# A change to a kernel

A Trainium2 kernel in raw Bass. Each change is traced through the code before it is run; then its result is given, and at the end why.

## The inputs

From the reference program:

~~~python
D_MODEL = 1024
BATCH = 1
SEQ = 1024
DEPTH = 1
CHUNK = 64
EPS = 1e-6
ATTN_HEADS = 16
ATTN_KV_HEADS = 4
Q_PER_KV = ATTN_HEADS // ATTN_KV_HEADS
HEAD_DIM = 64
ATTN_WIDTH = ATTN_HEADS * HEAD_DIM
KV_WIDTH = ATTN_KV_HEADS * HEAD_DIM
WINDOW = 128
WINDOW_CHUNKS = (WINDOW + CHUNK - 1) // CHUNK
BAND = WINDOW_CHUNKS * CHUNK
ROPE_THETA = 10000.0
SSD_EXPAND = 2
SSD_WIDTH = SSD_EXPAND * D_MODEL
SSD_HEAD_DIM = 64
SSD_HEADS = SSD_WIDTH // SSD_HEAD_DIM
SSD_GROUPS = 4
HEADS_PER_GROUP = SSD_HEADS // SSD_GROUPS
SSD_STATE = 128
CONV_WIDTH = 4
CONV_CHANNELS = SSD_WIDTH + 2 * SSD_GROUPS * SSD_STATE
IN_SIZES = (ATTN_WIDTH, KV_WIDTH, KV_WIDTH, ATTN_WIDTH, SSD_WIDTH, CONV_CHANNELS, SSD_HEADS, 2 * D_MODEL)
IN_WIDTH = 2 * ATTN_WIDTH + 2 * KV_WIDTH + SSD_WIDTH + CONV_CHANNELS + SSD_HEADS + 2 * D_MODEL
kernel_name = "hybrid_swa_sink_ssd_gated_merge"
_drawn_inputs = setup_inputs
def setup_inputs(seed: int = 0) -> dict:
    key = jax.random.key(seed)
    ks = jax.random.split(key, 20)
    f32 = jnp.float32
    x = jax.random.normal(ks[0], (BATCH, SEQ, D_MODEL), f32)
    norm_gain = 1.0 + 0.02 * jax.random.normal(ks[1], (DEPTH, D_MODEL), f32)
    w_in = jax.random.normal(ks[2], (DEPTH, D_MODEL, IN_WIDTH), f32) * D_MODEL ** -0.5
    b_gate = 0.02 * jax.random.normal(ks[3], (DEPTH, 2 * D_MODEL), f32)
    q_norm_gain = 1.0 + 0.02 * jax.random.normal(ks[4], (DEPTH, HEAD_DIM), f32)
    k_norm_gain = 1.0 + 0.02 * jax.random.normal(ks[5], (DEPTH, HEAD_DIM), f32)
    attn_sinks = 0.5 * jax.random.normal(ks[6], (DEPTH, ATTN_HEADS), f32)
    w_attn_proj = jax.random.normal(ks[7], (DEPTH, ATTN_WIDTH, D_MODEL), f32) * ATTN_WIDTH ** -0.5
    conv_w = jax.random.normal(ks[8], (DEPTH, CONV_WIDTH, CONV_CHANNELS), f32) * CONV_WIDTH ** -0.5
    conv_b = 0.02 * jax.random.normal(ks[9], (DEPTH, CONV_CHANNELS), f32)
    dt0 = jnp.exp(jax.random.uniform(ks[10], (DEPTH, SSD_HEADS), f32, np.log(1e-3), np.log(1e-1)))
    dt_bias = dt0 + jnp.log(-jnp.expm1(-dt0))
    a_log = jnp.log(jax.random.uniform(ks[11], (DEPTH, SSD_HEADS), f32, 1.0, 16.0))
    d_skip = 1.0 + 0.1 * jax.random.normal(ks[12], (DEPTH, SSD_HEADS), f32)
    ssd_norm_gain = 1.0 + 0.02 * jax.random.normal(ks[13], (DEPTH, SSD_WIDTH), f32)
    w_ssd_proj = jax.random.normal(ks[14], (DEPTH, SSD_WIDTH, D_MODEL), f32) * SSD_WIDTH ** -0.5
    w_out = jax.random.normal(ks[15], (DEPTH, D_MODEL, D_MODEL), f32) * D_MODEL ** -0.5
    return {"x": x, "norm_gain": norm_gain, "w_in": w_in, "b_gate": b_gate,
            "q_norm_gain": q_norm_gain, "k_norm_gain": k_norm_gain, "attn_sinks": attn_sinks,
            "w_attn_proj": w_attn_proj, "conv_w": conv_w, "conv_b": conv_b, "dt_bias": dt_bias,
            "a_log": a_log, "d_skip": d_skip, "ssd_norm_gain": ssd_norm_gain,
            "w_ssd_proj": w_ssd_proj, "w_out": w_out}
def setup_inputs(seed=0):
    import zlib
    import numpy as np
    out = dict(_drawn_inputs(seed))
    spreads = {}
    factors = {'norm_gain': 3.531,
     'b_gate': 8.0,
     'q_norm_gain': 8.0,
     'k_norm_gain': 8.0,
     'attn_sinks': 8.0,
     'conv_b': 14.408,
     'ssd_norm_gain': 29.4,
     'd_skip': 8.0}
    for name, (base, spread) in spreads.items():
        noise = np.random.default_rng([zlib.crc32(name.encode()), seed]).standard_normal(out[name].shape)
        drawn = base * np.exp(spread * noise) if base else spread * noise
        out[name] = __import__('jax').numpy.asarray(drawn.astype(out[name].dtype))
    for name, factor in factors.items():
        out[name] = (out[name] * factor).astype(out[name].dtype)
    return out
~~~

## The kernel

This version passes the check below. Parts that the changes do not touch are left out, as marked.

~~~python
import concourse.bass as bass
from concourse import mybir
from contextlib import ExitStack
P = 128
T = 1024
DM = 1024
NT = T // P
NK = DM // P
HALF = T // 2
CH = 64
HD = 64
NH = 16
NKV = 4
GROUPS = 4
HG = 8
NHS = GROUPS * HG
V0, K0, Q0, X0U, Z0 = 1, 3, 5, 13, 37
B2, B3, UNITS = 45, 77, 109
# ... lines 19 to 31 left out
class Chain:
    def __init__(self, eng, sem):
        self.eng, self.sem, self.n = eng, sem, 0
    def link(self, ins):
        ins.then_inc(self.sem, 1)
        self.n = self.n + 1
        self.eng.wait_ge(self.sem, self.n)
# ... lines 39 to 46 left out
def build(nc, a, out):
    f32, f32r = mybir.dt.float32, mybir.dt.float32r
    ALU, ACT, AX = mybir.AluOpType, mybir.ActivationFunctionType, mybir.AxisListType
    ds = bass.ds
    def dram(name, shape):
        return nc.dram_tensor(name, shape, f32, kind=SCRATCH).ap()
    q_d = dram("q_d", (8, P, T))
    k_d = dram("k_d", (2, P, CH + T))
    v_d = dram("v_d", (CH + T, NKV * HD))
# ... lines 56 to 63 left out
    with root:
        def sbuf(ctx, name, shape, dt=f32):
            return ctx.enter_context(nc.sbuf_tensor("sb_" + name, shape, dt))
        def sems(ctx, *names):
            return [ctx.enter_context(nc.semaphore(n)) for n in names]
# ... lines 69 to 84 left out
        X0 = sbuf(root, "X0", [P, 2, NK, T], f32r)
        def flat(ap):
            return ap.rearrange("p a b -> p (a b)")
        def matmuls(bank, slot, act, half):
            for k in range(NK):
                for wp, ap in ((0, 0), (0, 1), (1, 0)):
                    last = nc.tensor.matmul(bank, whl[:, slot, wp, k, :],
                                            act[:, ap, k, half * HALF:(half + 1) * HALF],
                                            start=(k == 0 and wp == 0 and ap == 0),
                                            stop=(k == NK - 1 and wp == 1))
            return last
# ... lines 96 to 99 left out
        w_in = sems(root, "w_in0", "w_in1")
        w_hi, w_lo, unit_done = sems(root, "w_hi", "w_lo", "unit_done")
        def load_w(sp, u, c, at):
            if u >= 2:
                sp.wait_ge(w_hi, at * c + (u - 1))
                sp.wait_ge(w_lo, at * c + (u - 1))
            src = a["w_units"][ds(at * c + u, 1)] if c else a["w_units"][u:u + 1]
            sp.dma_start(wst[:, u % 2].rearrange("p k c -> p (k c)"), src.rearrange("a p c -> (a p) c")).then_inc(w_in[u % 2], 16)
        def high(act, u, c, at):
            act.wait_ge(w_in[u % 2], at * (8 * c) + 16 * (u // 2 + 1))
            if u >= 2:
                act.wait_ge(unit_done, at * (2 * c) + 2 * (u - 1))
            split_high(u % 2).then_inc(w_hi, 1)
        def low(pool, u, c, at):
            pool.wait_ge(w_hi, at * c + (u + 1))
            split_low(u % 2).then_inc(w_lo, 1)
        with ExitStack() as ctx:
            cst1 = sbuf(ctx, "cst1", [P, NCONST - BLOCK1_CONSTS])
            const_tiles.append((BLOCK1_CONSTS, cst1))
            xrow = sbuf(ctx, "xrow", [P, NT, DM])
            gain = sbuf(ctx, "gain", [P, DM])
            cos = sbuf(ctx, "cos", [P, T])
            sin = sbuf(ctx, "sin", [P, T])
            staged = xrow
            res = sbuf(ctx, "res", [P, 2, T])
            cv = sbuf(ctx, "cv", [P, 2, T])
            gq = sbuf(ctx, "gq", [P, 2, T])
            sq = sbuf(ctx, "sq", [P, 2, T])
            ssx = sbuf(ctx, "ssx", [P, 2, NT])
            small = sbuf(ctx, "small", [P, 6, NT, NHS])
            neg_a = sbuf(ctx, "neg_a", [P, NHS])
            csT = sbuf(ctx, "csT", [NHS, T])
            zpad = sbuf(ctx, "zpad", [P, 256])
            F = ctx.enter_context(nc.psum_tensor("F1", [P, 4, 512], f32))
            M = ctx.enter_context(nc.psum_tensor("M1", [P, 4, 512], f32))
            (consts_in, gain_in, rope_in, x_sq, x_rt, xn_ready, xt_done, x_hi, x_lo, dve_step, dt_staged, dtT_done,
             dt_z, dt_e, dt_w, dt_l, dA_ready, cs_done, cs_a, v_staged, vT_done, v_ready, pads_set, pads_in,
             csT_done, csT_ready, cs_stored, gq_ready, rope_done, kss_done, k_rt, ssq_done, conv_done, silu_done,
             qst_rt, z_taken) = sems(
                ctx, "consts_in", "gain_in", "rope_in", "x_sq", "x_rt", "xn_ready", "xt_done", "x_hi", "x_lo",
                "dve_step", "dt_staged", "dtT_done", "dt_z", "dt_e", "dt_w", "dt_l", "dA_ready", "cs_done", "cs_a",
                "v_staged", "vT_done", "v_ready", "pads_set", "pads_in", "csT_done", "csT_ready", "cs_stored",
                "gq_ready", "rope_done", "kss_done", "k_rt", "ssq_done", "conv_done", "silu_done", "qst_rt",
                "z_taken")
            x_in = sems(ctx, *[f"x_in{i}" for i in range(NT)])
            pair_free = sems(ctx, "pair_free0", "pair_free1")
# ... lines 146 to 162 stand in the diff
                pool.wait_ge(pads_set, 1)
                for kt in range(2):
                    pool.dma_start(k_d[kt, :, 0:CH], zpad[:, 0:CH]).then_inc(pads_in, 16)
                pool.dma_start(v_d[0:CH, :], zpad[0:CH, :]).then_inc(pads_in, 16)
                low(pool, 0, 0, 0)
                with nc.gpsimd.Fori(0, (B2 + 1) // 2) as i:
                    for n in range(2):
                        low(pool, 1 + n, 2, i)
                pool.wait_ge(pads_in, 48)
            @block.scalar
            def _(act):
# ... lines 174 to 199 stand in the diff
                nc.scalar.activation(staged[0:NHS, 0, :], pair(0)[0:NHS, :], ACT.Copy).then_inc(pair_free[0], 1)
                high(act, 2, 0, 0)
                def stage_v(u):
                    act.wait_ge(unit_done, 2 * u + 2)
                    nc.scalar.activation(staged[:, u, :], pair(u % 2), ACT.Copy).then_inc(pair_free[u % 2], 1)
                    high(act, u + 2, 0, 0)
                def v_out(u, b):
                    act.wait_ge(vT_done, u)
                    nc.scalar.activation(res[:, u % 2, :], flat(M[:, b:b + 2, :]), ACT.Copy).then_inc(v_ready, 1)
                    act.wait_ge(v_ready, u)
                    act.dma_start(v_d[CH:, (u - V0) * P:(u - V0 + 1) * P].rearrange("(t p) c -> p t c", p=P),
                                  res[:, u % 2, :].rearrange("p (t c) -> p t c", t=NT)).then_inc(stored[u % 2], 16)
                stage_v(V0)
# ... lines 213 to 216 left out
                stage_v(V0 + 1)
                v_out(V0, 2)
# ... lines 219 to 222 left out
                v_out(V0 + 1, 0)
                act.wait_ge(csT_done, 1)
                nc.scalar.activation(csT[:, :], M[0:NHS, 2:4, :].rearrange("p b c -> p (b c)"), ACT.Copy).then_inc(csT_ready, 1)
                act.wait_ge(csT_ready, 1)
                act.dma_start(cs_d[:, :], csT[:, :]).then_inc(cs_stored, 16)
                def gain_and_square(p, g, done):
                    for h in range(2):
                        act.wait_ge(unit_done, done + h)
                        to = slice(h * HALF, (h + 1) * HALF)
                        nc.scalar.activation(gq[:, p, to], F[:, 2 * p + h, :], ACT.Identity, scale=C(g)).then_inc(gq_ready, 1)
                        last = nc.scalar.activation(sq[:, p, to], F[:, 2 * p + h, :], ACT.Square)
                    last.then_inc(pair_free[p], 1)
                for u in (K0, K0 + 1):
                    gain_and_square(u % 2, "k_gain", 2 * u + 1)
                    high(act, u + 2, 0, 0)
                for u in (K0, K0 + 1):
                    act.wait_ge(kss_done, u - K0 + 1)
# ... lines 240 to 256 stand in the diff
                                     bias=eps[:], scale=1.0 / HD).then_inc(qst_rt, 1)
                with nc.scalar.Fori(0, NX // 2) as i:
                    for s in range(2):
                        p = (X0U + s) % 2
                        high(act, X0U + s + 2, 2, i)
                        act.wait_ge(conv_done, i * 2 + (s + 1))
                        act.wait_ge(stored[p], i * 16 + 16 * ((X0U + s - 1) // 2))
                        nc.scalar.activation(res[:, p, :], cv[:, p, :], ACT.Silu, bias=C("conv_b")[:, ds(i * 2 + s, 1)]).then_inc(silu_done, 1)
                        act.wait_ge(silu_done, i * 2 + (s + 3))
                        act.dma_start(x_d[ds(i * 2 + s, 1), :, :], res[:, p, :]).then_inc(stored[p], 16)
                with nc.scalar.Fori(0, 4) as i:
                    for s in range(2):
                        p = (Z0 + s) % 2
                        act.wait_ge(unit_done, i * 4 + (2 * (Z0 + s) + 2))
                        act.wait_ge(stored[p], i * 16 + 16 * ((Z0 + s - 1) // 2))
                        nc.scalar.activation(res[:, p, :], pair(p), ACT.Silu).then_inc(z_taken, 1)
                        high(act, Z0 + s + 2, 2, i)
                        act.wait_ge(z_taken, i * 2 + (s + 1))
                        act.sem_inc(pair_free[p], 1)
                        act.dma_start(z_d[ds(i * 2 + s, 1), :, :], res[:, p, :]).then_inc(stored[p], 16)
                for p in range(2):
                    act.wait_ge(stored[p], 16 * 22)
                act.wait_ge(cs_stored, 16)
            @block.vector
            def _(dve):
                ch = Chain(dve, dve_step)
# ... lines 283 to 291 stand in the diff
                    dve.wait_ge(x_rt, i + 1)
                    ch.link(nc.vector.reciprocal(ssx[:, 1, i:i + 1], ssx[:, 0, i:i + 1]))
                    nc.vector.scalar_tensor_tensor(xrow[:, i, :], xrow[:, i, :], ssx[:, 1, i:i + 1], gain[:],
                                                   ALU.mult, ALU.mult).then_inc(xn_ready, 1)
                    if i >= 1:
                        x_low(i - 1)
                x_low(NT - 1)
                z, e, w, d, ln, t5 = (small[:, n] for n in range(6))
                def per_tile(name):
                    return C(name).unsqueeze(1).to_broadcast([P, NT, NHS])
                dve.wait_ge(dtT_done, 1)
                dve.wait_ge(consts_in, 32)
                ch.link(nc.vector.tensor_tensor(z, M[:, 0, 0:NT * NHS].rearrange("p (t h) -> p t h", t=NT), per_tile("dt_bias"), ALU.add))
                nc.vector.scalar_tensor_tensor(e, z, -1.0, z, ALU.mult, ALU.min).then_inc(dt_z, 1)
                dve.wait_ge(dt_e, 1)
                ch.link(nc.vector.tensor_scalar(w, e, 1.0, None, ALU.add))
                dve.sem_inc(dt_w, 1)
                ch.link(nc.vector.tensor_scalar(d, w, 1.0, None, ALU.subtract))
                ch.link(nc.vector.tensor_scalar(t5, d, 0.0, None, ALU.is_equal))
                ch.link(nc.vector.tensor_tensor(d, d, t5, ALU.add))
                ch.link(nc.vector.reciprocal(d, d))
                ch.link(nc.vector.tensor_tensor(d, d, e, ALU.mult))
                dve.wait_ge(dt_l, 1)
                ch.link(nc.vector.tensor_tensor(ln, ln, d, ALU.mult))
                ch.link(nc.vector.tensor_tensor(t5, t5, e, ALU.mult))
                ch.link(nc.vector.tensor_tensor(ln, ln, t5, ALU.add))
                ch.link(nc.vector.scalar_tensor_tensor(dt_sb, z, 0.0, ln, ALU.max, ALU.add))
                ch.link(nc.vector.tensor_scalar(neg_a[:], neg_a[:], -1.0, None, ALU.mult))
                nc.vector.tensor_tensor(z, dt_sb, neg_a[:].unsqueeze(1).to_broadcast([P, NT, NHS]), ALU.mult).then_inc(dA_ready, 1)
                dve.wait_ge(cs_done, 1)
                ch.link(nc.vector.tensor_copy(cs_sb, M[:, 0, 0:NT * NHS].rearrange("p (t h) -> p t h", t=NT)))
                ch.link(nc.vector.tensor_copy(z, M[:, 1, 0:NT * NHS].rearrange("p (t h) -> p t h", t=NT)))
                nc.vector.tensor_tensor(t5, z, cs_sb, ALU.subtract).then_inc(cs_a, 1)
                def rotate(p, gq_count, slot_stored, norm=None, steps=4):
                    dve.wait_ge(gq_ready, gq_count)
                    for b in (0, 64):
                        for src, dst in ((b, b + 32), (b + 32, b)):
                            sw = nc.vector.tensor_tensor(cv[dst:dst + 32, p, :], gq[src:src + 32, p, :], sin[src:src + 32, :], ALU.mult)
                    ch.link(sw)
                    dve.wait_ge(stored[p], slot_stored)
                    ch.link(nc.vector.tensor_tensor(res[:, p, :], gq[:, p, :], cos[:], ALU.mult))
                    last = nc.vector.tensor_tensor(res[:, p, :], res[:, p, :], cv[:, p, :], ALU.add)
                    if norm is None:
                        last.then_inc(rope_done, 1)
                    else:
                        ch.link(last)
                dve.wait_ge(rope_in, 32)
                for u in (K0, K0 + 1):
                    rotate(u % 2, 2 * (u - K0 + 1), 16 * ((u - 1) // 2), norm=True)
                for u in (K0, K0 + 1):
                    dve.wait_ge(k_rt, u - K0 + 1)
                    ch.link(nc.vector.reciprocal(sq[:, u % 2, :], sq[:, u % 2, :]))
                    nc.vector.tensor_tensor(res[:, u % 2, :], res[:, u % 2, :], sq[:, u % 2, :], ALU.mult).then_inc(rope_done, 1)
                for i in ch.loop(nc.vector.Fori, 4, 4):
                    for s in range(2):
                        rotate((Q0 + s) % 2, i * 4 + (2 * s + 6), i * 16 + 16 * ((Q0 + s - 1) // 2))
                dve.wait_ge(qst_rt, 1)
                ch.link(nc.vector.reciprocal(rq_sb[:], rq_sb[:]))
                nc.vector.tensor_scalar(rq_sb[:], rq_sb[:], HD ** -0.5, None, ALU.mult)
                cw = C("conv_w").rearrange("p (n k) -> p n k", k=4)
                for i in ch.loop(nc.vector.Fori, NX // 2, 6):
                    for s in range(2):
                        p = (X0U + s) % 2
                        acc, raw = cv[:, p, :], pair(p)
                        def tap(k):
                            return cw[:, ds(i * 2 + s, 1), k:k + 1].rearrange("p a b -> p (a b)")
                        dve.wait_ge(unit_done, i * 4 + (2 * (X0U + s) + 2))
                        dve.wait_ge(silu_done, i * 2 + s + 1)
                        ch.link(nc.vector.tensor_scalar(acc, raw, tap(3), None, ALU.mult))
                        for back in (1, 2, 3):
                            ins = nc.vector.scalar_tensor_tensor(acc[:, back:], raw[:, 0:T - back], tap(3 - back), acc[:, back:], ALU.mult, ALU.add)
                            if back < 3:
                                ch.link(ins)
                        ins.then_inc(conv_done, 1)
                        dve.wait_ge(conv_done, i * 2 + (s + 1))
                        dve.sem_inc(pair_free[p], 1)
            @block.tensor
            def _(pe):
                pe.sem_inc(ssq_done, 2)
# ... lines 371 to 382 stand in the diff
                    if free is not None:
                        pe.wait_ge(pair_free[p], free)
                    for h in range(2):
                        matmuls(F[:, 2 * p + h, :], p, X0, h).then_inc(unit_done, 1)
                def v_rows(u, b):
                    pe.wait_ge(pair_free[u % 2], u // 2 + 1)
                    for t in range(NT):
                        last = nc.tensor.transpose(M[:, b + t // 4, (t % 4) * P:(t % 4 + 1) * P],
# ... lines 391 to 398 stand in the diff
                last.then_inc(dtT_done, 1)
                unit(0, V0 + 2, 1)
                v_rows(V0, 2)
                pe.wait_ge(dA_ready, 1)
                dA = small[:, 0].rearrange("p t h -> p (t h)")
                nc.tensor.matmul(M[:, 0, 0:NT * NHS], C("tri"), dA, start=True, stop=True)
                nc.tensor.matmul(M[:, 1, 0:NT * NHS], C("ones"), dA, start=True, stop=True).then_inc(cs_done, 1)
                unit(1, K0 + 1, 1)
                pe.wait_ge(cs_a, 1)
                v_rows(V0 + 1, 0)
                pe.wait_ge(v_ready, 1)
                for t in range(NT):
                    last = nc.tensor.transpose(M[0:NHS, 2 + t // 4, (t % 4) * P:(t % 4 + 1) * P], cs_sb[:, t, :], C("ident"))
                last.then_inc(csT_done, 1)
                unit(0, K0 + 2, 2)
                pe.wait_ge(v_ready, 2)
                pe.wait_ge(csT_ready, 1)
                for u in (K0, K0 + 1):
                    pe.wait_ge(pair_free[u % 2], u // 2 + 1)
                    for h in range(2):
                        last = nc.tensor.matmul(M[:, 2 * (u - K0) + h, :], C("head_ones"), sq[:, u % 2, h * HALF:(h + 1) * HALF], start=True, stop=True)
                    last.then_inc(kss_done, 1)
                with nc.tensor.Fori(0, 4) as i:
                    for s in range(2):
                        unit((Q0 + s) % 2, i * 2 + (Q0 + s + 1), i + (Q0 + s) // 2)
                    for s in range(2):
                        p = (Q0 + s) % 2
                        pe.wait_ge(pair_free[p], i + ((Q0 + s) // 2 + 1))
                        if s == 0:
                            pe.wait_ge(k_rt, 2)
                        for t in range(NT):
                            last = nc.tensor.matmul(M[:, 0, ds(i * 4 + (t * NH + 2 * s), 2)], sq[:, p, t * P:(t + 1) * P], C("head_sel"), start=True, stop=True)
                        last.then_inc(ssq_done, 1)
                with nc.tensor.Fori(0, NX // 2) as i:
                    for s in range(2):
                        unit((X0U + s) % 2, i * 2 + (X0U + s + 1), i + (X0U + s) // 2)
                with nc.tensor.Fori(0, 4) as i:
                    for s in range(2):
                        unit((Z0 + s) % 2, i * 2 + (Z0 + s + 1), i + (Z0 + s) // 2)
        with ExitStack() as ctx:
            qs = sbuf(ctx, "qs", [P, 8, P])
            ks = sbuf(ctx, "ks", [P, 2, CH + P])
# ... lines 441 to 460 left out
            F = ctx.enter_context(nc.psum_tensor("F2", [P, 2, 512], f32))
            S = ctx.enter_context(nc.psum_tensor("S2", [P, 2, 512], f32))
            Tb = ctx.enter_context(nc.psum_tensor("T2", [P, 2, 512], f32))
            O = ctx.enter_context(nc.psum_tensor("O2", [P, 2, 512], f32))
            (sc_done, xr_done, pt_done, pv_done, brt_done, cb_done, ot_done, yg_done, st_done, yt_done) = sems(
                ctx, "sc_done", "xr_done", "pt_done", "pv_done", "brt_done", "cb_done", "ot_done", "yg_done", "st_done",
                "yt_done")
            (step2, negm_ready, sinkm_ready, rsum_ready, xdt_ready, orow_ready, cbm_ready, seg_ready, wT_ready, yrow_ready,
             state_ready, yout_ready) = sems(
                ctx, "step2", "negm_ready", "sinkm_ready", "rsum_ready", "xdt_ready", "orow_ready", "cbm_ready", "seg_ready", "wT_ready",
                "yrow_ready", "state_ready", "yout_ready")
            (probs_ready, sinke_ready, pT_ready, brow_ready, oT_ready, dec_ready, half_taken) = sems(
                ctx, "probs_ready", "sinke_ready", "pT_ready", "brow_ready", "oT_ready", "dec_ready", "half_taken")
            (xd_ready, xdd_ready, sdec_ready) = sems(ctx, "xd_ready", "xdd_ready", "sdec_ready")
            (q_in, k_in, x2_in, v_in, bc_in, cs_in, z_in, o_stored, y_stored) = sems(
                ctx, "q_in", "k_in", "x2_in", "v_in", "bc_in", "cs_in", "z_in", "o_stored", "y_stored")
            f_stored = sems(ctx, "f_stored0", "f_stored1")
            block = ctx.enter_context(nc.Block())
            @block.sync
            def _(sp):
                with nc.sync.Fori(0, NT) as j:
                    at_j = sp.snap(j * P)
                    sp.wait_ge(sc_done, j * 4 + 1)
                    sp.dma_start(qs[:], q_d[:, :, ds(at_j, P)].rearrange("n p t -> p n t")).then_inc(q_in, 16)
                    sp.dma_start(ks[:], k_d[:, :, ds(at_j, CH + P)].rearrange("n p t -> p n t")).then_inc(k_in, 16)
                    sp.wait_ge(xr_done, j * 4 + 1)
                    sp.wait_ge(xd_ready, j * 4 + 1)
                    sp.dma_start(xb[:], x_d[0:16, :, ds(at_j, P)].rearrange("n p t -> p n t")).then_inc(x2_in, 16)
                    sp.wait_ge(pv_done, j * 2 + 1)
                    for half in range(2):
                        sp.dma_start(vs[:, half, :], v_d[ds(at_j + half * CH, P), :]).then_inc(v_in, 16)
                    load_w(sp, B2 + 2, 4, j)
                    sp.wait_ge(yg_done, j * 4 + 1)
                    sp.dma_start(bc[:], x_d[16:24, :, ds(at_j, P)].rearrange("n p t -> p n t")).then_inc(bc_in, 16)
                    sp.wait_ge(seg_ready, j * 4 + 1)
                    sp.dma_start(csb[:], cs_d[:, ds(at_j, P)].partition_broadcast(P)).then_inc(cs_in, 16)
                    sp.wait_ge(o_stored, j * 16 + 16)
                    sp.dma_start(zo[:], z_d[0:8, :, ds(at_j, P)].rearrange("n p t -> p n t")).then_inc(z_in, 16)
                    for n in range(3, 6):
                        load_w(sp, B2 + n, 4, j)
            @block.tensor
            def _(pe):
                for sem, credit in ((sc_done, 1), (xr_done, 1), (pv_done, 1), (yg_done, 1)):
                    pe.sem_inc(sem, credit)
                with nc.tensor.Fori(0, NT) as j:
                    def at(n, k):
                        return j * n + k
                    def scores(r):
                        u = r % 2
                        for c in range(4):
                            for half in range(2):
                                last = nc.tensor.matmul(S[64 * half:64 * half + 64, u, c * P:(c + 1) * P],
                                                        qs[64 * u:64 * u + 64, 4 * (r // 2) + c, 64 * half:64 * half + 64],
                                                        ks[64 * u:64 * u + 64, r // 2, 64 * half:64 * half + P], start=True, stop=True)
                        last.then_inc(sc_done, 1)
                    def transpose4(bank, src, done):
                        for c in range(4):
                            last = nc.tensor.transpose(bank[:, c * P:(c + 1) * P], src(c), C("ident"))
                        last.then_inc(done, 1)
# ... lines 520 to 537 left out
                    def attend(r):
# ... lines 539 to 543 left out
                        for c in range(4):
                            to = (4 * (r % 2) + c) * HD
                            for half in range(2):
                                last = nc.tensor.matmul(O[64 * half:64 * half + 64, b, to:to + HD],
                                                        pT[:, r % 2, c, 64 * half:64 * half + 64],
                                                        vs[:, half, r * HD:(r + 1) * HD], start=True, stop=True)
                        if r % 2:
                            last.then_inc(pv_done, 1)
# ... lines 552 to 555 left out
                    def b_rows_and_cb():
# ... lines 557 to 559 left out
                        for g in range(GROUPS):
                            last = nc.tensor.matmul(S[:, 1, g * P:(g + 1) * P], bc[:, g, :], bc[:, 4 + g, :], start=True, stop=True)
                        last.then_inc(cb_done, 1)
# ... lines 563 to 586 left out
                    def half_unit(h):
                        n = h // 2
                        if h % 2 == 0:
                            pe.wait_ge(w_hi, at(4, B2 + n + 1))
                            pe.wait_ge(w_lo, at(4, B2 + n + 1))
                        pe.wait_ge(half_taken, at(8, h + 1))
                        matmuls(F[:, h % 2, :], (B2 + n) % 2, X0, h % 2).then_inc(unit_done, 1)
# ... lines 594 to 629 left out
            def _(dve):
                ch = Chain(dve, step2)
                dve.sem_inc(yout_ready, 2)
                dve.sem_inc(yrow_ready, 1)
                dve.sem_inc(seg_ready, 1)
                nc.vector.memset(state[:], 0.0).then_inc(state_ready, 1)
                ch.link(nc.vector.tensor_scalar(stat[:, 5, :], C("sinks"), -1.0, None, ALU.mult))
                for j in ch.loop(nc.vector.Fori, NT, 4 * 3 + 1 + 4):
                    def at(n, k):
                        return j * n + k
                    def per_head(ap, lo, n, width=HD):
                        return ap[:, ds(j, 1), lo:lo + n].rearrange("p a h -> p (a h)").unsqueeze(2).to_broadcast([P, n, width])
                    def maxima(r):
                        dve.wait_ge(sc_done, at(4, r + 2))
                        bank = S[:, r % 2, :].rearrange("p (c m) -> p c m", c=4)
                        ch.link(nc.vector.tensor_scalar(bank[0:CH, :, 0:CH], bank[0:CH, :, 0:CH],
                                                        C("pad_mask")[0:CH, ds(j, 1)], None, ALU.add))
                        h4 = slice(4 * r, 4 * r + 4)
                        ch.link(nc.vector.tensor_reduce(stat[:, 0, h4], bank, AX.X, ALU.max))
                        ch.link(nc.vector.scalar_tensor_tensor(stat[:, 1, h4], stat[:, 0, h4], -1.0,
                                                               rq_sb[:, ds(j, 1), h4].rearrange("p a h -> p (a h)"), ALU.mult, ALU.mult))
                        nc.vector.tensor_tensor(negm[:, h4], stat[:, 1, h4], stat[:, 5, h4], ALU.min).then_inc(negm_ready, 1)
                    def x_dt(r):
                        dve.wait_ge(xr_done, at(4, r + 2))
                        nc.vector.tensor_tensor(xdt[:, r, :].rearrange("p (h d) -> p h d", d=HD),
                                                Tb[:, r % 2, :].rearrange("p (h d) -> p h d", d=HD),
                                                per_head(dt_sb, 8 * r, 8), ALU.mult).then_inc(xdt_ready, 1)
                    def seg(g):
# ... lines 658 to 661 left out
                        for h in range(HG):
                            last = nc.vector.tensor_scalar(dec[:, g % 2, h, :], csb[:, HG * g + h, :],
                                                           cs_sb[:, ds(j, 1), HG * g + h:HG * g + h + 1].rearrange("p a h -> p (a h)"),
                                                           0.0, ALU.subtract, ALU.min)
                        last.then_inc(seg_ready, 1)
                    def o_rows(b):
                        dve.wait_ge(pv_done, at(2, b + 2))
                        inv = stat[:, 4, 8 * b:8 * b + 8].unsqueeze(2).to_broadcast([P, 8, HD])
                        nc.vector.tensor_tensor(orow[:, b, :].rearrange("p (h d) -> p h d", d=HD),
                                                O[:, b, :].rearrange("p (h d) -> p h d", d=HD), inv, ALU.mult).then_inc(orow_ready, 1)
                    def o_out(b):
# ... lines 673 to 675 left out
                        to = flat(zo[:, 4 * b:4 * b + 4, :])
                        nc.vector.tensor_tensor(to, to, Tb[:, b, :], ALU.mult).then_inc(oT_ready, 1)
                    def weights_T(g):
                        dve.wait_ge(dec_ready, at(4, g + 1))
                        nc.vector.tensor_tensor(dec[:, g % 2], dec[:, g % 2], cbm[:, g, :].unsqueeze(1).to_broadcast([P, HG, P]),
                                                ALU.mult).then_inc(wT_ready, 1)
# ... lines 682 to 693 left out
                    def y_out(g):
# ... lines 695 to 697 left out
                        to = flat(yo[:, 4 * g:4 * g + 4, :])
                        nc.vector.tensor_tensor(to, to, Tb[:, g % 2, :], ALU.add).then_inc(yout_ready, 1)
# ... lines 700 to 711 left out
                    nc.vector.reciprocal(stat[:, 4, :], stat[:, 3, :]).then_inc(rsum_ready, 1)
# ... lines 713 to 718 left out
                    nc.vector.tensor_tensor(cbm[:], S[:, 1, :].rearrange("p (g l) -> p g l", g=GROUPS),
                                            C("tri").unsqueeze(1).to_broadcast([P, GROUPS, P]), ALU.mult).then_inc(cbm_ready, 1)
# ... lines 721 to 736 left out
            def _(act):
                act.sem_inc(half_taken, 2)
                act.sem_inc(o_stored, 16)
                for p in range(2):
                    act.sem_inc(f_stored[p], 16)
                with nc.scalar.Fori(0, NT) as j:
                    def at(n, k):
                        return j * n + k
                    def exps(r):
                        act.wait_ge(negm_ready, at(4, r + 1))
                        for c in range(4):
                            h = 4 * r + c
                            last = nc.scalar.activation(probs[:, r % 2, c, :], S[:, r % 2, c * P:(c + 1) * P], ACT.Exp,
                                                        bias=negm[:, h:h + 1], scale=rq_sb[:, ds(j, 1), h:h + 1].rearrange("p a h -> p (a h)"),
                                                        accum_out=stat[:, 2, h:h + 1])
                        last.then_inc(probs_ready, 1)
# ... lines 753 to 760 left out
                    def take_half(h):
                        n, p = h // 2, (h // 2) % 2
                        act.wait_ge(unit_done, at(8, 2 * B2 + h + 1))
                        if h % 2 == 0:
                            act.wait_ge(f_stored[p], at(32, 16 * (n // 2) + 16))
                        nc.scalar.activation(fres[:, p, (h % 2) * HALF:(h % 2 + 1) * HALF], F[:, h % 2, :], ACT.Copy).then_inc(half_taken, 1)
                        if h % 2:
                            high(act, B2 + n + 2, 4, j)
                            act.wait_ge(half_taken, at(8, h + 3))
                            to = z_d[ds(j * 2 + (8 + n), 1)] if n < 2 else g_d[ds(j * 2 + (n - 2), 1)]
                            act.dma_start(to, fres[:, p, :]).then_inc(f_stored[p], 16)
# ... lines 772 to 791 left out
                    act.dma_start(o_d[:, :, ds(j * P, P)].rearrange("n p t -> p n t"), zo[:]).then_inc(o_stored, 16)
# ... lines 793 to 801 left out
            def _(pool):
                pool.sem_inc(xd_ready, 1)
                with nc.gpsimd.Fori(0, NT) as j:
# ... lines 805 to 808 left out
                    def x_dd(g):
                        pool.wait_ge(xdt_ready, at(4, g + 1))
                        nc.gpsimd.tensor_tensor(xdd[:, g, :].rearrange("p (h d) -> p h d", d=HD),
                                                xdt[:, g, :].rearrange("p (h d) -> p h d", d=HD),
                                                per_head(de_sb, HG * g, HG), ALU.mult).then_inc(xdd_ready, 1)
                    def decay_state(g):
                        pool.wait_ge(yg_done, at(4, g + 2))
                        to = state[:, g, :].rearrange("p (h d) -> p h d", d=HD)
                        nc.gpsimd.tensor_tensor(to, to, per_head(cd_sb, HG * g, HG), ALU.mult).then_inc(sdec_ready, 1)
                    pool.wait_ge(x2_in, at(16, 16))
                    nc.gpsimd.tensor_tensor(yo[:], xb[:], C("d_skip").unsqueeze(2).to_broadcast([P, 16, P]), ALU.mult).then_inc(xd_ready, 4)
# ... lines 820 to 832 left out
                    pool.dma_start(y_d[:, :, ds(j * P, P)].rearrange("n p t -> p n t"), yo[:]).then_inc(y_stored, 16)
                    pool.wait_ge(y_stored, at(16, 16))
        with ExitStack() as ctx:
# ... lines 836 to 840 left out
            F = ctx.enter_context(nc.psum_tensor("F3", [P, 4, 512], f32))
            M = ctx.enter_context(nc.psum_tensor("M3", [P, 4, 512], f32))
            (step3, silu3, gated, y_sq, sq_done, act_hi, act_lo, gateA_ready, gateB_ready, gr_ready, ms_done, ms_rt, rms_ready,
             acc_ready, m_hi, m_lo, rows_in, row_done, out_ready, out_stored) = sems(
                ctx, "step3", "silu3", "gated", "y_sq", "sq_done", "act_hi", "act_lo", "gateA_ready", "gateB_ready", "gr_ready",
                "ms_done", "ms_rt", "rms_ready", "acc_ready", "m_hi", "m_lo", "rows_in", "row_done", "out_ready", "out_stored")
            o_in = sems(ctx, *[f"o_in{k}" for k in range(NK)])
            gateA_in = sems(ctx, "gateA_in0", "gateA_in1")
            y_in = sems(ctx, "y_in0", "y_in1")
            merge_in = sems(ctx, "merge_in0", "merge_in1")
            a_stored = sems(ctx, "a_stored0", "a_stored1")
            pair3_free = sems(ctx, "pair3_free0", "pair3_free1")
# ... lines 853 to 868 left out
            def _(sp):
                def load_gateA(i, s):
                    sp.dma_start(acc_tile(i, s), row(g_d[ds(i * 2 + s, 1)])).then_inc(gateA_in[s], 16)
                def load_y(X, q0, i, s):
                    sp.dma_start(tile(X, 1, i, s), row(y_d[ds(i * 2 + (q0 + s), 1)])).then_inc(y_in[s], 16)
                    sp.dma_start(tile(X, 0, i, s), row(z_d[ds(i * 2 + (8 + q0 + s), 1)])).then_inc(y_in[s], 16)
                def load_merge(i, s):
                    sp.dma_start(gate[:, s, :], row(g_d[ds(i * 2 + (8 + s), 1)])).then_inc(merge_in[s], 16)
                    sp.dma_start(part[:, s, :], row(a_d[ds(i * 2 + s, 1)])).then_inc(merge_in[s], 16)
                for s in range(2):
                    sp.sem_inc(a_stored[s], 16)
# ... lines 880 to 893 left out
                for s in range(2):
                    sp.wait_ge(unit_done, 2 * (B3 + 8))
                    sp.wait_ge(act_lo, NK + 7 + s)
                    load_y(X1, 8, 0, s)
                def pass1_turn(i, s):
# ... lines 899 to 901 left out
                    sp.dma_start(row(a_d[ds(i * 2 + s, 1)]), acc_tile(i, s)).then_inc(a_stored[s], 16)
# ... lines 903 to 912 left out
                def load_rows(i, s):
                    sp.dma_start(acc_tile(i, s), a["x"][ds(i * (2 * P) + s * P, P), :]).then_inc(rows_in, 16)
# ... lines 915 to 928 left out
                for c in range(2):
                    for t in range(NT):
                        sp.wait_ge(out_ready, 8 + NT * c + t + 1)
                        to = slice(c * HALF, (c + 1) * HALF)
                        sp.dma_start(out[t * P:(t + 1) * P, to], acc[:, t, to]).then_inc(out_stored, 16)
                sp.wait_ge(out_stored, 16 * 2 * NT)
            @block.gpsimd
            def _(pool):
                ch = Chain(pool, sq_done)
                nc.gpsimd.memset(ms, 0.0).then_inc(y_sq, 1)
                def squares(X, k0, i, s):
                    pool.wait_ge(gated, i * 2 + (k0 + s + 1))
                    nc.gpsimd.tensor_tensor(part[:, s, :], tile(X, 1, i, s), tile(X, 1, i, s), ALU.mult).then_inc(y_sq, 1)
# ... lines 942 to 958 left out
            def _(act):
# ... lines 960 to 983 left out
                def merged_high(i, s, h):
                    act.wait_ge(acc_ready, i * 4 + (2 * s + h + 1))
                    to = slice(h * HALF, (h + 1) * HALF)
# ... lines 987 to 999 left out
            def _(dve):
# ... lines 1001 to 1024 left out
                for i in ch.loop(nc.vector.Fori, 4, 8):
                    for s in range(2):
                        for h in range(2):
                            to = slice(h * HALF, (h + 1) * HALF)
# ... lines 1029 to 1040 left out
                for c in range(2):
                    for t in range(NT):
# ... lines 1043 to 1046 left out
                        to = acc[:, t, c * HALF:(c + 1) * HALF]
                        nc.vector.tensor_tensor(to, to, row_bank(t), ALU.add).then_inc(out_ready, 1)
            @block.tensor
            def _(pe):
                pe.sem_inc(out_ready, 8)
                def unit3(n, act, i, free=True, by_tile=False):
# ... lines 1053 to 1057 left out
                    for h in range(2):
                        if by_tile and h == 0:
                            for k in range(NK):
                                pe.wait_ge(act_lo, k + 1)
                                for wp, ap in ((0, 0), (0, 1), (1, 0)):
                                    last = nc.tensor.matmul(F[:, 2 * s, :], whl[:, 1 - s, wp, k, :], act[:, ap, k, 0:HALF],
# ... lines 1064 to 1079 left out
                for h in range(2):
                    last = nc.tensor.matmul(M[:, h, :], C("ones"), ms[:, h * HALF:(h + 1) * HALF], start=True, stop=True)
# ... lines 1082 to 1086 left out
                with nc.tensor.Fori(0, 2) as c:
                    for kp in range(4):
# ... lines 1089 to 1092 left out
                        for k in (2 * kp, 2 * kp + 1):
                            pe.wait_ge(m_lo, 2 * k + 2)
                            for t in range(NT):
# ... lines 1096 to 1100 left out
                                for wp, ap in ((0, 0), (1, 0), (0, 1)):
                                    w_half = whl[:, slot, wp].rearrange("p k c -> p (k c)")
                                    last = nc.tensor.matmul(row_bank(t), X0[:, ap, k, t * P:(t + 1) * P],
# ... lines 1104 to 1108 left out
def kernel(**inputs):
# ... lines 1110 to 1133 left out
    cos = np.tile(np.cos(ang), (4, 1)).astype(np.float32)
    sin = np.tile(np.concatenate([np.sin(ang), -np.sin(ang)]), (2, 1)).astype(np.float32)
# ... lines 1136 to 1154 left out
~~~

## The check

Each version is built for the chip and then run in the instruction-level simulator with its race detector on. The run must end, and the outputs must be finite and agree with the reference within bounds. A version can fail by a data race, a semaphore race, a deadlock, NaN or inf, wrong values, a read of memory that it has not written, or a refusal by the build. The simulator fills memory that was never written with NaN and refuses most reads of bytes that still belong to an earlier tile.

## Change 1, to the kernel above

~~~diff
--- before.py
+++ after.py
@@ -146,17 +146,31 @@
             stored = sems(ctx, "stored0", "stored1")
             def pair(p):
                 return F[:, 2 * p:2 * p + 2, :].rearrange("p b c -> p (b c)")
+            def x_banks(i):
+                return (M[:, 0:2, :], M[:, 2:4, :], F[:, 2:4, :])[i % 3]
             block = ctx.enter_context(nc.Block())
             @block.sync
             def _(sp):
                 for i in range(NT):
                     sp.dma_start(xrow[:, i, :], a["x"][i * P:(i + 1) * P, :]).then_inc(x_in[i], 16)
-                load_w(sp, 0, 0, 0)
+                    if i == 3:
+                        load_w(sp, 0, 0, 0)
                 load_w(sp, 1, 0, 0)
-                with nc.sync.Fori(0, (B2 - 1) // 2) as i:
+                sp.dma_start(cos[:, :], a["cos"]).then_inc(rope_in, 16)
+                sp.dma_start(sin[:, :], a["sin"]).then_inc(rope_in, 16)
+                for u in range(2, Q0 + 2):
+                    load_w(sp, u, 0, 0)
+                for u in (K0, K0 + 1):
+                    sp.wait_ge(rope_done, u - K0 + 1)
+                    sp.dma_start(k_d[u - K0, :, CH:], res[:, u % 2, :]).then_inc(stored[u % 2], 16)
+                with nc.sync.Fori(0, 4) as i:
+                    for s in range(2):
+                        load_w(sp, Q0 + 2 + s, 2, i)
+                        sp.wait_ge(rope_done, i * 2 + (3 + s))
+                        sp.dma_start(q_d[ds(i * 2 + s, 1), :, :], res[:, (Q0 + s) % 2, :]).then_inc(stored[(Q0 + s) % 2], 16)
+                with nc.sync.Fori(0, (B2 + 2 - Q0 - 10) // 2) as i:
                     for n in range(2):
-                        load_w(sp, 2 + n, 2, i)
-                load_w(sp, B2 + 1, 0, 0)
+                        load_w(sp, Q0 + 10 + n, 2, i)
             @block.gpsimd
             def _(pool):
                 nc.gpsimd.memset(zpad[:], 0.0).then_inc(pads_set, 1)
@@ -174,26 +188,23 @@
                 act.dma_start(cst[:, :], a["consts"][:, 0:BLOCK1_CONSTS]).then_inc(consts_in, 16)
                 act.dma_start(cst1[:, :], a["consts"][:, BLOCK1_CONSTS:]).then_inc(consts_in, 16)
                 act.dma_start(gain[:, :], a["gain"]).then_inc(gain_in, 16)
-                act.dma_start(cos[:, :], a["cos"]).then_inc(rope_in, 16)
-                act.dma_start(sin[:, :], a["sin"]).then_inc(rope_in, 16)
                 act.wait_ge(dve_step, 1)
                 act.sem_inc(silu_done, 2)
                 def x_high(i):
                     act.wait_ge(xt_done, i + 1)
-                    b = 2 * (i % 2)
-                    nc.scalar.activation(X0[:, 0, :, i * P:(i + 1) * P], M[:, b:b + 2, :].rearrange("p b (k t) -> p (b k) t", t=P),
+                    nc.scalar.activation(X0[:, 0, :, i * P:(i + 1) * P], x_banks(i).rearrange("p b (k t) -> p (b k) t", t=P),
                                          ACT.Copy).then_inc(x_hi, 1)
                 for i in range(NT):
                     act.wait_ge(x_in[i], 16)
                     nc.scalar.activation(cv[:, 0, :], xrow[:, i, :], ACT.Square, accum_out=ssx[:, 0, i:i + 1]).then_inc(x_sq, 1)
                     act.wait_ge(x_sq, i + 1)
                     nc.scalar.activation(ssx[:, 0, i:i + 1], ssx[:, 0, i:i + 1], ACT.Sqrt, bias=eps[:], scale=1.0 / DM).then_inc(x_rt, 1)
-                    if i == 1:
-                        high(act, 0, 0, 0)
-                        high(act, 1, 0, 0)
                     if i >= 1:
                         x_high(i - 1)
+                    if i == 4:
+                        high(act, 0, 0, 0)
                 x_high(NT - 1)
+                high(act, 1, 0, 0)
                 act.wait_ge(consts_in, 32)
                 nc.scalar.activation(neg_a[:], C("a_log"), ACT.Exp)
                 act.wait_ge(unit_done, 2)
@@ -240,17 +251,12 @@
                     b = 2 * (u - K0)
                     nc.scalar.activation(sq[:, u % 2, :], M[:, b:b + 2, :].rearrange("p b c -> p (b c)"), ACT.Sqrt,
                                          bias=eps[:], scale=1.0 / HD).then_inc(k_rt, 1)
-                for u in (K0, K0 + 1):
-                    act.wait_ge(rope_done, u - K0 + 1)
-                    act.dma_start(k_d[u - K0, :, CH:], res[:, u % 2, :]).then_inc(stored[u % 2], 16)
                 with nc.scalar.Fori(0, 4) as i:
                     for s in range(2):
                         p = (Q0 + s) % 2
                         act.wait_ge(ssq_done, i * 2 + (1 + s))
                         gain_and_square(p, "q_gain", i * 4 + (2 * (Q0 + s) + 1))
                         high(act, Q0 + s + 2, 2, i)
-                        act.wait_ge(rope_done, i * 2 + (3 + s))
-                        act.dma_start(q_d[ds(i * 2 + s, 1), :, :], res[:, p, :]).then_inc(stored[p], 16)
                 act.wait_ge(ssq_done, 10)
                 nc.scalar.activation(rq_sb[:].rearrange("p t (b u i) -> p (t b) u i", b=2, u=2),
                                      M[:, 0, 0:NT * NH].rearrange("p (tb i u) -> p tb u i", i=4, u=2), ACT.Sqrt,
@@ -283,9 +289,8 @@
                 ch.link(nc.vector.memset(eps[:], EPS))
                 def x_low(i):
                     dve.wait_ge(x_hi, i + 1)
-                    b = 2 * (i % 2)
                     to = slice(i * P, (i + 1) * P)
-                    nc.vector.tensor_tensor(X0[:, 1, :, to], M[:, b:b + 2, :].rearrange("p b (k t) -> p (b k) t", t=P),
+                    nc.vector.tensor_tensor(X0[:, 1, :, to], x_banks(i).rearrange("p b (k t) -> p (b k) t", t=P),
                                             X0[:, 0, :, to].bitcast(f32), ALU.subtract).then_inc(x_lo, 1)
                 dve.wait_ge(gain_in, 16)
                 for i in range(NT):
@@ -371,12 +376,17 @@
                 pe.wait_ge(consts_in, 32)
                 for i in range(NT):
                     pe.wait_ge(xn_ready, i + 1)
-                    if i >= 2:
-                        pe.wait_ge(x_lo, i - 1)
+                    if i >= 3:
+                        pe.wait_ge(x_lo, i - 2)
                     for k in range(NK):
-                        last = nc.tensor.transpose(M[:, 2 * (i % 2) + k // 4, (k % 4) * P:(k % 4 + 1) * P],
+                        last = nc.tensor.transpose(x_banks(i)[:, k // 4, (k % 4) * P:(k % 4 + 1) * P],
                                                    xrow[:, i, k * P:(k + 1) * P], C("ident"))
                     last.then_inc(xt_done, 1)
+                    if i == NT // 2:
+                        pe.wait_ge(x_lo, NT // 2)
+                        pe.wait_ge(w_hi, 1)
+                        pe.wait_ge(w_lo, 1)
+                        matmuls(F[:, 0, :], 0, X0, 0).then_inc(unit_done, 1)
                 def unit(p, hi, free):
                     pe.wait_ge(w_hi, hi)
                     pe.wait_ge(w_lo, hi)
@@ -391,8 +401,8 @@
                                                    staged[:, u, t * P:(t + 1) * P], C("ident"))
                     last.then_inc(vT_done, 1)
                 pe.wait_ge(x_lo, NT)
-                for u in (0, V0):
-                    unit(u % 2, u + 1, None)
+                matmuls(F[:, 1, :], 0, X0, 1).then_inc(unit_done, 1)
+                unit(V0 % 2, V0 + 1, None)
                 pe.wait_ge(pair_free[0], 1)
                 for t in range(NT):
                     last = nc.tensor.transpose(M[:, 0, t * NHS:(t + 1) * NHS], staged[0:NHS, 0, t * P:(t + 1) * P], C("ident")[0:NHS, 0:NHS])
~~~

### Trace

1. Hunks in order.
 - `x_banks(i)` rotates x transposes over M 0-1, M 2-3 and F 2-3.
 - SP loads unit 0 after x tile 3, takes the cos/sin loads, and takes the K and Q stores from `res` (`rope_done`, `stored`, `k_d`, `q_d`). Its weight loads are re-split.
 - ACT drops the cos/sin loads, uses `x_banks`, and moves `high(0)` to i = 4 and `high(1)` after `x_high(7)`.
 - ACT drops both K and Q store blocks together with their `rope_done` waits.
 - DVE `x_low` uses `x_banks`.
 - PE waits on `x_lo` at distance three, runs unit 0's half 0 after tile 4 and half 1 after `x_lo >= NT`, then unit 1.

2. Do the rotated banks hold? Tiles 0..7 use M01, M23, F23, M01, M23, F23, M01, M23. Tile 3 waits `x_lo >= 1`, so `x_low(0)` has finished with M01. Tile 5 waits for 3, so `x_low(2)` is done, and tile 7 waits for 5. `x_low(i)` itself waits `x_hi >= i + 1`, so ACT's read is finished too. Shapes stay [P, 2, 512]. Unit 1 writes F 2-3 only after `x_lo >= 8`, which covers tile 5's readers. Closed.

3. Is the early half matmul fed? Half 0 reads X0 columns 0..511, tiles 0..3, and PE waits `x_lo >= 4`. It also waits `w_hi >= 1` and `w_lo >= 1` for slot 0. It writes F bank 0, which no x tile uses. Half 1 reads tiles 4..7 after `x_lo >= 8`. `unit_done` goes 1, 2, then 3, 4 for unit 1, as before. ACT's write of `staged` slot 0 (an alias of `xrow`) waits `unit_done >= 2`, which still follows all transposes.

4. Can that place hang? At i = 4, ACT runs `x_high(3)`, needing `xt_done >= 4`, then `high(0)`, needing only the weight DMA. DVE reaches `x_low(3)` in its trip 4. Pool's `low(0)` needs `w_hi >= 1`. None needs PE beyond tile 4's transposes. ACT's later `x_high(5)` needs tile 5, which PE issues after the matmul. `high(1)` waits for `w_in[1] >= 16`, loaded with no condition. No cycle.

5. Are all weights loaded once? Straight loads cover 0, 1 and 2..6. The Q loop loads `Q0 + 2 + s` stepped by 2, giving 7..14. The last loop has (45 + 2 - 5 - 10) // 2 = 16 trips, giving 15..46. Formerly 2..45 plus 46. Slot parity is unchanged, and each load waits for the split of u-2.

6. Are the `stored` counts intact? V stores bring each to 16, K stores to 32, and four Q stores per slot to 96. ACT's X loop waits `16 * ((13 - 1) // 2)` = 96 for s = 0 and 96 for s = 1. Twelve X and four Z stores per slot end at 22 * 16. DVE (for the X and Z stores, ACT) waits for `stored[p]` before overwriting `res`, so each later store follows the earlier one's full 16. The Trainium skill warns that intermediate counts from concurrent DMAs can mislead, but that overlap does not occur here. The `rope_in` wait takes the full 32.

7. Could SP's new order starve ACT? SP loads 7, waits `rope_done >= 3`, stores, then loads 8. `rope_done` 3 needs unit 5, whose weights were loaded before the K stores. ACT's `high(7)` finds load 7 already issued. K's `rope_done` 1 and 2 need units 3 and 4 only. For trip 1, load 9 waits `w_hi >= 8`, supplied by `high(7)`. The last Q trip has the same shape. No hang.

8. What did the removed ACT waits protect? `gain_and_square` writes `gq[:, p, to]` and `sq[:, p, to]`, while DVE's `rotate` reads `gq[:, p]`. Middle trips: ACT runs gain(5), high(7), gain(6), high(8), gain(7). `high(8)` waits for load 8, which SP issues after `rope_done >= 3`. So gain(7) follows the rotation of unit 5. `high(9)` waits for load 9, issued after `rope_done >= 4`, so gain(8) follows the rotation of unit 6. The last trip, units 11 and 12, keeps this pattern. The steady state is ordered through the weight DMA.

9. Does the first Q trip have the same cover? Unit 5 has p = 1, the slot K0 = 3 used. Formerly ACT waited `rope_done` 1 and 2 before the loop. Now it goes from the second K `Sqrt` (`k_rt` = 2) straight to `ssq_done >= 1`, met by PE's credit of 2, and then `unit_done >= 11`. Load 7 would carry `rope_done` 2, but `high(7)` comes after gain(5).

10. Can `unit_done` 11 carry a DVE step? PE's `unit(1, 6, 2)` waits `w_hi >= 6`, `w_lo >= 6` and `pair_free[1] >= 2`. The sixth split is `high(5)`, made from load 5. SP issues loads 5 and 6 before any `rope_done` wait. `pair_free[1]` reaches 2 from ACT's gain(3). Pool's `low` waits only on `w_hi`. PE's preceding `kss_done` matmuls wait on `pair_free`, `v_ready` and `csT_ready`, all from ACT. The `k_rt >= 2` wait stands after the units and comes from ACT as well. No link from DVE's K rotation or normalisation exists.

11. The colliding accesses follow. DVE, after `k_rt >= 1`, does `reciprocal(sq[:, 1, :], sq[:, 1, :])` and then multiplies `res[:, 1]` by `sq[:, 1]`, with `rope_done` only at the end. ACT's gain(5) writes `sq[:, 1, 0:512]` with `ACT.Square`. It also writes `gq[:, 1, 0:512]`, which `rotate(1, 2, 16, norm=True)` reads after `gq_ready >= 2`. Neither pair is ordered. Gain(6) is covered by `high(7)`, since load 7 follows `rope_done` 2, so slot 0 is safe and slot 1 is not.

12. Weighing: banks, weights, counts and progress close. The handover from K to Q on slot 1 of `gq` and `sq` lost its only order in every schedule. Wrong K values could follow, but the race detector should meet the unordered accesses first. The forecast is a data race in SBUF.

Verdict before the run: it fails with a data race (chance of passing: 5 in 100).

### Result

The version failed with a data race.

~~~text
RaceCondition: Single-core race (core 0)
WRITE(sb_gq) without proper synchronization with prior op READ(sb_gq) which is DVE instruction #43, but this WRITE is only synchronized with DVE instructions through #42.
Prior Instruction I-570 : DVE TensorTensor wait:S[gq_ready]>=2 out=[dt.float32@sb_cv_set+66560:[[2048, 32], [1, 1024]]] in=[dt.float32@sb_gq_set+1024:[[2048, 32], [1, 1024]], dt.float32@sb_sin_set:[[1024, 32], [1, 1024]]] op=AluOpType.mult 
Current Instruction I-319 : ACT Activation wait:S[unit_done]>=R[Activation_tmp_316] out=[dt.float32@sb_gq_set+1024:[[2048, 128], [1, 512]]] in=[dt.float32@F1_set+1024:[[2048, 128], [1, 512]], 0, dt.float32@sb_cst1_set+120:[[316, 128], [1, 1]], 0] func=ActivationFunctionType.Identity  update:S[gq_ready]++1
~~~

## Trying a fix

Step 11 found it. The message's DVE #43, waiting `gq_ready` >= 2, is K unit 3's rotation reading `gq` slot 1 (offset 1024); ACT I-319 is unit 5's gain, synchronised only through #42. ACT's removed `rope_done` waits were the missing order.

~~~diff
--- before.py
+++ after.py
@@ -252,4 +252,5 @@
                     nc.scalar.activation(sq[:, u % 2, :], M[:, b:b + 2, :].rearrange("p b c -> p (b c)"), ACT.Sqrt,
                                          bias=eps[:], scale=1.0 / HD).then_inc(k_rt, 1)
+                act.wait_ge(rope_done, 2)
                 with nc.scalar.Fori(0, 4) as i:
                     for s in range(2):
~~~

`rope_done` 2 follows every K read of `gq` and `sq`, so the gains of units 5 and 6 come after them; the stores stay on SP. DVE needs only earlier gains, V stores, `k_rt` and `rope_in` to reach 2, so no cycle appears. `rope_done` 3 needs `gq_ready` 6, issued after this wait. Later trips keep step 8's order through weight loads. The remaining risk is a fault hidden behind the first, in those loads or in left-out lines. Chance of passing: 88 in 100.

The patched version passed the check.

The patched version passed, which confirms that a DVE-to-ACT order was missing at the handover; it was not run on a chip. The patch cures both slot-1 reuses, in `gq` and `sq`, and keeps the stores on SP. Unit 5 strictly needs only `rope_done` 1, so waiting for 2 also gives up its overlap with K unit 4's normalisation. No other printed place shows the same gap.

## Why change 1 failed

The rule comes from the code and the Trainium skill's overview: engines run independently and only semaphores order them. Before the change, `act.wait_ge(rope_done, u - K0 + 1)` stood ahead of the K stores on ACT and so also kept the Q gains behind DVE's K work. A chip could overwrite K data still being read; actual corruption was not run.

The trace in hindsight. Steps 9 to 11 decided it, by tracing unit 5's waits and finding no K rotation behind them. The message confirms the `gq` pair.

Step 7 is false in "ACT's `high(7)` finds load 7 already issued". Load 7 follows `rope_done >= 2` and the K stores, while in the failing version ACT could arrive earlier and had to wait. Its no-hang finding survives, because both K Sqrt operations already stand before that wait.

The `sq` fault of step 11 is sound from the code, but the message does not name it; the same wait in the patched version orders it. The patched version also keeps the rotated banks, the early half matmul and the re-split loads, so the simulator accepts these.

To carry over. When DMA issues move to another queue, list every wait removed with them and check which buffer reuses on the old engine those waits also ordered, above all the first trip after a handover, where a credited semaphore and the steady-state load chain give no cover.
